# A change to a kernel

A Trainium2 kernel in raw Bass. Each change is traced through the code before it is run; then its result is given, and at the end why.

## The inputs

From the reference program:

~~~python
D_MODEL = 1024
BATCH = 1
SEQ = 128
DEPTH = 2
DEC_BATCH = 1
DEC_SEQ = 512
PAST_LEN = 128
GRID_W = 64
POS_BASE = 10000.0
N_EVEN = (DEPTH + 1) // 2
N_ODD = DEPTH // 2
N_DIR = 2
A_HEADS = 12
A_HEAD_DIM = 64
D_A = A_HEADS * A_HEAD_DIM
DECAY_LORA = 64
AAA_LORA = 64
GATE_LORA = 128
B_GROUPS = 4
B_GROUP_DIM = 64
D_B = B_GROUPS * B_GROUP_DIM
D_C = 512
CONV_WIDTH = 31
D_HEADS = 4
D_HEAD_DIM = 128
D_D = D_HEADS * D_HEAD_DIM
CHUNK = 128
N_EXPERTS = 16
D_EXPERT = 1024
EC_FACTOR = 2
RMS_EPS = 1e-6
LN_EPS = 1e-5
GN_EPS = 64e-5
kernel_name = 'hybrid_rwkv7_fnet_conformer_gmlp_ec_moe_diffusion_step'
~~~

The reference program's inputs, by name, type and shape:

~~~text
x_prompt: float32 [1, 128, 1024]
x_sample: float32 [1, 512, 1024]
state_wkv: float32 [1, 1, 2, 12, 64, 64]
c: float32 [1, 1024]
c_ctx: float32 [1024]
mod_w: float32 [2, 1024, 6144]
mod_b: float32 [2, 6144]
norm_mix: float32 [2, 1024]
norm_ffn: float32 [2, 1024]
final_norm: float32 [1024]
ev_w_in: float32 [1, 1024, 2560]
ev_w_out: float32 [1, 1024, 1024]
ev_mu_rkv: float32 [1, 3, 768]
ev_mu_wag: float32 [1, 3, 1024]
ev_w0: float32 [1, 2, 768]
ev_w1: float32 [1, 2, 1024, 64]
ev_w2: float32 [1, 2, 64, 768]
ev_a0: float32 [1, 2, 768]
ev_a1: float32 [1, 2, 1024, 64]
ev_a2: float32 [1, 2, 64, 768]
ev_g1: float32 [1, 1024, 128]
ev_g2: float32 [1, 128, 768]
ev_k_k: float32 [1, 768]
ev_k_a: float32 [1, 768]
ev_r_k: float32 [1, 12, 64]
ev_gn_w: float32 [1, 768]
ev_gn_b: float32 [1, 768]
od_w_in: float32 [1, 1024, 2048]
od_w_out: float32 [1, 1024, 1024]
od_conv_w: float32 [1, 31, 512]
od_conv_b: float32 [1, 512]
od_cln_g: float32 [1, 512]
od_cln_b: float32 [1, 512]
od_vln_g: float32 [1, 512]
od_vln_b: float32 [1, 512]
od_w_s: float32 [1, 4, 128, 128]
od_b_s: float32 [1, 4, 128]
moe_router: float32 [2, 1024, 16]
moe_router_b: float32 [2, 16]
moe_w_gate: float32 [2, 16, 1024, 1024]
moe_w_up: float32 [2, 16, 1024, 1024]
moe_w_down: float32 [2, 16, 1024, 1024]
~~~

## The kernel

This version passes the check below. Parts that the changes do not touch are left out, as marked.

~~~python
from contextlib import ExitStack, contextmanager
import numpy as np
import concourse.bass as bass
from concourse import mybir
ALU = mybir.AluOpType
ACT = mybir.ActivationFunctionType
AX = mybir.AxisListType
F32 = mybir.dt.float32
F32R = mybir.dt.float32r
U8 = mybir.dt.uint8
U32 = mybir.dt.uint32
P = 128
D = 1024
KC = D // P
NS, NP = 512, 128
T = NS + NP
NT = T // P
ST = NS // P
SEGS = ((0, 0, NS), (1, NS, T))
HP = 6
HD = 64
E = 16
CAPS, CAPP = 2 * NS // E, 2 * NP // E
CAP = CAPS + CAPP
# ... lines 25 to 44 left out
def bcast(ap, axis, n):
    ap = ap.unsqueeze(axis)
    shape = list(ap.shape)
    shape[axis] = n
    return ap.broadcast_to(shape)
def build(nc, t):
    ctx = ExitStack()
    with ctx:
        def sb(name, shape, dt=F32):
            return ctx.enter_context(nc.sbuf_tensor(name, shape, dt))
        lasting, passing = {}, {}
        scope = []
        def sem(name):
            if name.startswith(("slab", "act_done", "dve_done", "pool_done", "sp_done", "pe_done", "swdma")):
                if name not in lasting:
                    lasting[name] = ctx.enter_context(nc.semaphore(name))
                return lasting[name]
            if name not in passing:
                passing[name] = scope[-1].enter_context(nc.semaphore(name))
            return passing[name]
# ... lines 65 to 76 left out
        mod = sb("mod", [P, 2, 6, KC, 2])
        gain = sb("gain", [P, 4, KC, 2])
# ... lines 79 to 82 left out
        tokstat = sb("tokstat", [P, 2, NT])
        route_bias = sb("route_bias", [P, NT, E])
        work = {}
        ps = ctx.enter_context(nc.psum_tensor("ps", [P, 8, 512], F32))
        psf = ps[:, :, :].rearrange("p b n -> p (b n)")
        def pair(q):
            return psf[:, q * 1024:q * 1024 + T]
# ... lines 90 to 141 left out
        def route_add(pe, i, w, src, seg, start=False, stop=False):
# ... lines 143 to 184 left out
        def keep_busy(pe, bank, n):
            for _ in range(n):
                pe.matmul(ps[:, bank, 0:P], ident, ident, start=True, stop=True)
# ... lines 188 to 193 left out
        class Carve:
            def __init__(self, at=0):
                self.at = at
                self.area, self.size = work["area"], work["size"]
            def __call__(self, *shape, parts=P):
                n = int(np.prod(shape))
                ap = self.area[0:parts, self.at:self.at + n]
                self.at += n
                assert self.at <= self.size, self.at
                if len(shape) == 1:
                    return ap
                names = "abcde"[:len(shape)]
                kw = {names[i]: shape[i] for i in range(1, len(shape))}
                return ap.rearrange(f"p ({' '.join(names)}) -> p {' '.join(names)}", **kw)
        ident = C("ident")
        for name in [f"slab{n}" for n in range(8)] + ["slab_free"] + ["act_done", "dve_done", "pool_done", "sp_done", "pe_done"]:
            sem(name)
        act_done, dve_done, pool_done, sp_done = (sem(e + "_done") for e in ("act", "dve", "pool", "sp"))
        @contextmanager
        def mixer_memory(layer):
            with ExitStack() as mem:
# ... lines 215 to 218 left out
                size = 32416
                area = mem.enter_context(nc.sbuf_tensor(f"wk_{layer}", [P, size], F32))
                work.update(area=area, size=size, mix=mix, lora=lora, tables=tables, m8=m8)
# ... lines 222 to 242 stand in the diff
            act.activation(tokstat[:, 0], token_sums(q), ACT.Sqrt, bias=eps[:, 0:1]).then_inc(sem("ms_root"), 1)
# ... lines 244 to 266 left out
        def norm(l, n, prefetch=None):
# ... lines 268 to 302 left out
        def first_weights():
            cv = Carve(PAIR0[0])
            return cv(KC, 3, P), cv(2, P)
        def load_pair0(sp):
            win, w2 = first_weights()
# ... lines 308 to 318 left out
            sp.wait_ge(sem("slab_free"), 1).then_inc(sem("slab_free"), -1)
# ... lines 320 to 331 left out
            last.then_inc(sem("slab_free"), 1)
            if final:
                pe.drain().then_inc(sem("rows_ready"), 1)
        def mod_turn(pe, parts, bank=6):
# ... lines 336 to 343 left out
        def take_mods(dve, a, b, bank=6):
# ... lines 345 to 381 left out
                    sp.sem_inc(sem("slab_free"), RING)
# ... lines 383 to 494 left out
                    def done(*names):
                        act.wait_ge(act_done, 1).then_inc(act_done, -1)
                        for name in names:
                            act.sem_inc(sem(name), 1)
# ... lines 499 to 528 left out
                    def done(n=1):
                        dve.wait_ge(dve_done, n).then_inc(dve_done, -n)
# ... lines 531 to 586 left out
        def even_heads():
# ... lines 588 to 594 left out
            win = ca(KC, 3, P)
# ... lines 596 to 604 left out
            vtok = ca(NT, P)
# ... lines 606 to 608 left out
            lw0 = ca(T)
# ... lines 610 to 614 left out
            stin = ca(2, HD)
# ... lines 616 to 625 stand in the diff
            tri = C("tri").rearrange("p (z n) -> p z n", z=2)
            lv = work["m8"]
# ... lines 628 to 642 left out
            with stage() as block:
# ... lines 644 to 663 left out
                    sp.wait_ge(sem("slab_free"), RING).then_inc(sem("slab_free"), -RING)
# ... lines 665 to 691 left out
                def _(pe):
                    HALF = ((0, HD), (HD, P))
# ... lines 694 to 952 left out
                def _(act):
                    def done(*names):
                        act.wait_ge(act_done, 1).then_inc(act_done, -1)
                        for name in names:
                            act.sem_inc(sem(name), 1)
                    def copy_raw(s, q, *names):
# ... lines 959 to 965 stand in the diff
# ... lines 966 to 1102 left out
                def _(pool):
                    pool.memset(s0, 0.0).then_inc(pool_done, 1)
                    pool.memset(gnv, 0.0).then_inc(pool_done, 1)
                    pool.wait_ge(pool_done, 2).then_inc(pool_done, -2)
# ... lines 1107 to 1113 stand in the diff
                            pool.tensor_copy(out[:, 0:NS + 1:NS], src[:, 1:NS + 2:NS]).then_inc(pool_done, 1)
                            pool.tensor_copy(out[:, NS - 1:T:NP], src[:, NS - 2:T - 1:NP]).then_inc(pool_done, 1)
# ... lines 1116 to 1126 left out
                def _(dve):
                    def done(n=1):
                        dve.wait_ge(dve_done, n).then_inc(dve_done, -n)
# ... lines 1130 to 1140 left out
                    def decay(z, lw=lw):
# ... lines 1142 to 1149 left out
                        dve.tensor_tensor(rel[:, z, :, 1:P + 1], rel[:, z, :, 1:P + 1], bcast(ctr, 2, P), ALU.subtract).then_inc(dve_done, 1)
                        dve.tensor_scalar(rel[:, z, :, 0], ctr, -1.0, None, ALU.mult).then_inc(dve_done, 1)
# ... lines 1152 to 1158 stand in the diff
                        dve.scalar_tensor_tensor(rkv[:, s], out, col("mu", s), src, ALU.mult, ALU.add).then_inc(dve_done, 1)
# ... lines 1160 to 1367 left out
        def out_proj(l):
            with stage() as block:
                @block.sync
# ... lines 1371 to 1376 stand in the diff
                        if m < 2:
                            last = out_chunk(pe, m, HP - 1, False, True)
                        else:
# ... lines 1380 to 1383 left out
                            if m == 4:
# ... lines 1385 to 1390 stand in the diff
                    sum_and_route_next(pe)
# ... lines 1392 to 1400 left out
                def _(dve):
                    fold_router(dve, l)
                    dve.wait_ge(sem("x_back"), 16).then_inc(sem("x_back"), -16)
                    for m in range(KC):
# ... lines 1405 to 1407 left out
                        for r, a, b in SEGS:
                            dve.scalar_tensor_tensor(x[:, m, a:b], pair(OUT_AT[m])[:, a:b], mod[:, l, 2, m, r:r + 1], x[:, m, a:b], ALU.mult, ALU.add).then_inc(dve_done, 1)
# ... lines 1410 to 1500 stand in the diff
                        dve.wait_ge(dve_done, n).then_inc(dve_done, -n)
# ... lines 1502 to 1512 left out
                    dve.tensor_reduce(mx, aff, AX.X, ALU.add).then_inc(dve_done, 1)
                    done()
# ... lines 1515 to 1556 stand in the diff
            XS = (xs0, xs1)
            GATE, UP, DOWN = range(3)
            MATRICES = ((GATE, 0), (UP, 0), (GATE, 1), (UP, 1), (DOWN, 0), (DOWN, 1))
            def bank_of(kind, ee):
                return 4 * ee + (0 if kind == GATE else 2)
            def across(b):
                return ps[:, b:b + 2].rearrange("p b (c s) -> p (b c) s", c=4)[:, :, 0:CAP]
            def spread(b):
                return psf[:, b * 512:b * 512 + NSP]
            def turned_hid(b):
# ... lines 1567 to 1577 stand in the diff
                            sp.wait_ge(sem("slab_free"), 1).then_inc(sem("slab_free"), -1)
                            load_raw(sp, l, i, n)
                        for n in range(RAW):
                            sp.wait_ge(sem("slab_free"), 1).then_inc(sem("slab_free"), -1)
                            load_raw(sp, l, i + 1, n)
# ... lines 1583 to 1589 stand in the diff
                @block.gpsimd
                def _(pool):
# ... lines 1592 to 1604 stand in the diff
                    pool.sem_inc(sem("ys0_free"), 1)
                    pool.sem_inc(sem("ys1_free"), 1)
                    for i in range(E // 2):
                        for ee in range(2):
# ... lines 1609 to 1614 stand in the diff
                            pool.indirect_dma_start(t["ysum"][:, :], bass.IndirectOffsetOnAxis(idx[:, e:e + 1], 0), ys[:, ee], None,
                                                    compute_op=ALU.add).then_inc(sem("swdma_y"), 16)
# ... lines 1617 to 1623 left out
                    pool.wait_ge(sem("ys1_free"), 1).then_inc(sem("ys1_free"), -1)
# ... lines 1625 to 1635 stand in the diff
                        return last
# ... lines 1637 to 1643 stand in the diff
                        return last
# ... lines 1645 to 1655 left out
                                last.then_inc(sem("slab_free"), 1)
# ... lines 1657 to 1661 left out
                        last.then_inc(sem("xs_turned"), 1)
                    def turn_hid(ee):
                        pe.wait_ge(sem("hid_ready"), 1).then_inc(sem("hid_ready"), -1)
                        for k in range(NSP // P):
                            last = pe.transpose(ps[:, 4 * ee + k // 4, (k % 4) * P:(k % 4 + 1) * P], hid[:, k * P:(k + 1) * P], ident)
# ... lines 1667 to 1673 stand in the diff
                        matrix(0, lambda: turn_xs(1))
                        pe.wait_ge(sem("y0_read"), 1).then_inc(sem("y0_read"), -1)
                        matrix(1)
                        pe.wait_ge(sem("xs_ready"), 1).then_inc(sem("xs_ready"), -1)
# ... lines 1678 to 1684 left out
                    pe.wait_ge(sem("xs_ready"), 1).then_inc(sem("xs_ready"), -1)
# ... lines 1686 to 1699 left out
                    keep_busy(pe, 0, 6)
                    sum_x(pe, 1)
# ... lines 1702 to 1711 stand in the diff
                        for q in range(2):
                            act.activation(ys[0:CAPS, ee, 512 * q:512 * q + 512], ps[64 * q:64 * q + CAPS, bank_of(DOWN, ee)], ACT.Copy).then_inc(act_done, 1)
# ... lines 1714 to 1721 left out
                    def copy_hid(ee):
                        act.wait_ge(sem("samples_turned"), 1).then_inc(sem("samples_turned"), -1)
                        act.activation(hid_slots(XS[ee])[0], turned_hid(4 * ee)[0], ACT.Copy).then_inc(sem("hT_ready"), 1)
# ... lines 1725 to 1738 stand in the diff
# ... lines 1739 to 1743 left out
# ... lines 1744 to 1752 stand in the diff
                            dve.wait_ge(dve_done, 1).then_inc(dve_done, -1)
                            for k, (a, b) in enumerate(((0, 512), (512, NSP))):
                                dve.scalar_tensor_tensor(hid[:, a:b], th[:, a:b], half[:, ee, k:k + 1], spread(bank_of(UP, ee))[:, a:b], ALU.mult, ALU.mult).then_inc(dve_done, 1)
                            dve.wait_ge(dve_done, 2).then_inc(dve_done, -2)
# ... lines 1757 to 1772 stand in the diff
                    for m in range(KC):
# ... lines 1774 to 1777 left out
# ... lines 1778 to 1802 stand in the diff
            sq = cv(2, T)
            root = cv(T)
# ... lines 1805 to 1808 left out
            B, A, V_, U = 4, 0, 12, 8
            turned = lambda q: (q + 1) % 3
            place = lambda q: pair(turned(q) if q < 3 else q)
# ... lines 1812 to 1815 left out
# ... lines 1816 to 1828 stand in the diff
# ... lines 1829 to 1835 left out
                    def tile(m, by, ready):
# ... lines 1837 to 1843 stand in the diff
                        for (a, b), s in zip(both, src):
# ... lines 1845 to 1866 left out
                    for c in range(KC):
                        pe.wait_ge(sem("h_sample"), 1).then_inc(sem("h_sample"), -1)
# ... lines 1869 to 1875 stand in the diff
                    tile(A, "dve", "tile_a")
# ... lines 1877 to 1921 left out
                    where = (2, 0, 1)
# ... lines 1923 to 2038 left out
                def _(dve):
# ... lines 2040 to 2059 left out
                    def taps(c, first, last):
                        for k in range(first, last):
                            src = xp[:, c, k:k + WO]
                            to = acc[:, c] if k % 2 == 0 else acc2
# ... lines 2064 to 2088 left out
                    def scale(dst, tag, c):
# ... lines 2090 to 2127 left out
                    for c in range(4):
# ... lines 2129 to 2134 stand in the diff
                            dve.scalar_tensor_tensor(x[:, m, a:b], place(out_place(m))[:, a:b], mod[:, 1, 2, m, r:r + 1], x[:, m, a:b], ALU.mult, ALU.add).then_inc(dve_done, 1)
# ... lines 2136 to 2157 stand in the diff
    p = np.arange(P)
# ... lines 2159 to 2167 left out
    two = np.eye(2)
# ... lines 2169 to 2172 left out
    row = np.concatenate([np.sin(ar), np.cos(ar)]).reshape(4, P, 8).transpose(1, 0, 2)
# ... lines 2174 to 2185 left out
        same = (si // (2 * b) == ti // (2 * b)) & (si // b != ti // b)
# ... lines 2187 to 2191 left out
        both = np.stack([np.cos(a), np.sin(a)], axis=1) / np.sqrt(n * 64.0)
# ... lines 2193 to 2195 left out
def kernel(**inputs):
# ... lines 2197 to 2229 left out
    t["hrow"] = nc.dram_tensor("hrow", (T, D), F32).ap()
    t["xsave"] = nc.dram_tensor("xsave", (D, T), F32).ap()
    t["ysum"] = nc.dram_tensor("ysum", (T, D), F32).ap()
# ... lines 2233 to 2237 left out
~~~

## The check

Each version is built for the chip and then run in the instruction-level simulator with its race detector on. The run must end, and the outputs must be finite and agree with the reference within bounds. A version can fail by a data race, a semaphore race, a deadlock, NaN or inf, wrong values, a read of memory that it has not written, or a refusal by the build. The simulator fills memory that was never written with NaN and refuses most reads of bytes that still belong to an earlier tile.

## Change 1, to the kernel above

~~~diff
--- before.py
+++ after.py
@@ -222,21 +222,26 @@
                 yield
                 work.clear()
         RAW = 6
+        raw = nc.alloc_sbuf_tensor_at("raw", [P, RAW, 4, D], F32, offset=nc.sbuf_usable_end // 32 * 32 - RAW * 4 * D * 4)
+        LOW, HIGH = 7968, 7968 + 4 * 4 * D
+        def slot(l, n):
+            return (n + 2 * l) % RAW
         @contextmanager
         def expert_memory(layer):
             with ExitStack() as mem:
                 def tile(name, shape, dt=F32):
                     work[name] = mem.enter_context(nc.sbuf_tensor(f"{name}_{layer}", shape, dt))
-                tile("raw", [P, RAW, 4, D])
                 tile("xs0", [P, KC, CAPS + 32])
                 tile("xs1", [P, KC, CAPS + 32])
                 tile("rows", [P, NT, D])
                 tile("diag", [P, 2, KC, P])
-                tile("shift", [P, 2, D])
+                tile("low", [P, 2560])
                 tile("idx", [CAP, E + 2], U32)
-                tile("pick", [48, CAPS], U32)
+                tile("pick", [80, CAPS], U32)
+                tile("idx_a", [CAPS, E], U32)
+                tile("first_wins", [CAPS, E], U8)
                 tile("val", [CAP, E + 2])
-                work.update(area=work["raw"][:, RAW - 1:].rearrange("p a c n -> p (a c n)"), size=4 * D)
+                work.update(area=work["low"], size=2560)
                 yield
                 work.clear()
         def root_rates(act, q=3):
@@ -616,10 +621,10 @@
             sout = ca(2, HD)
             stmp = ca(2, P)
             ecc = ca(2, NT)
-            raw, shf, rkv, kk = x[:, 0:2], x[:, 2:4], x[:, 4:7], x[:, 7]
+            proj, shf, rkv, kk = x[:, 0:2], x[:, 2:4], x[:, 4:7], x[:, 7]
             lw = (lw0, kk)
-            icl = (raw[:, 0], shf[:, 0])
-            ysb, yc, ysq, root, gate = raw[:, 0], raw[:, 1], lw0, rkv[:, 1], shf[:, 1]
+            icl = (proj[:, 0], shf[:, 0])
+            ysb, yc, ysq, root, gate = proj[:, 0], proj[:, 1], lw0, rkv[:, 1], shf[:, 1]
             place = (1, 0, 1)
             headones = C("headones")
             eye64 = C("eye64")
@@ -959,7 +964,7 @@
                         act.wait_ge(sem("e_ready"), 1).then_inc(sem("e_ready"), -1)
                         if s == VV:
                             act.wait_ge(sem("r_shifted"), 1).then_inc(sem("r_shifted"), -1)
-                        act.activation(raw[:, place[s]], pair(q), ACT.Copy).then_inc(act_done, 1)
+                        act.activation(proj[:, place[s]], pair(q), ACT.Copy).then_inc(act_done, 1)
                         done("raw_ready", "e_read", *names)
                     def decay_tanh(z, lw=lw, q=None):
                         if z == 0:
@@ -1107,7 +1112,7 @@
                     pool.sem_inc(sem("s0_zero"), 1)
                     with pool.Fori(0, HP) as i:
                         for s in (K, Q, VV):
-                            src, out = raw[:, place[s]], shf[:, place[s]]
+                            src, out = proj[:, place[s]], shf[:, place[s]]
                             pool.wait_ge(sem("raw_ready"), 1).then_inc(sem("raw_ready"), -1)
                             pool.tensor_tensor(out[:, 1:T - 1], src[:, 0:T - 2], src[:, 2:T], ALU.add).then_inc(pool_done, 1)
                             pool.wait_ge(pool_done, 1).then_inc(pool_done, -1)
@@ -1152,7 +1157,7 @@
                         done(2)
                         dve.sem_inc(sem("rel_ready"), 1)
                     def shift(s):
-                        src, out = raw[:, place[s]], shf[:, place[s]]
+                        src, out = proj[:, place[s]], shf[:, place[s]]
                         dve.wait_ge(sem("shf_ready"), 1).then_inc(sem("shf_ready"), -1)
                         dve.scalar_tensor_tensor(out, out, 0.5, src, ALU.mult, ALU.subtract).then_inc(dve_done, 1)
                         done()
@@ -1371,6 +1376,10 @@
                 def _(sp):
                     load_router(sp, l)
                     sp.dma_start(x[:, :, :], t["xsave"].rearrange("(c p) n -> p c n", p=P)).then_inc(sem("x_back"), 16)
+                    load_raw(sp, l, 0, 0)
+                    sp.wait_ge(sem("first_out_used"), 1).then_inc(sem("first_out_used"), -1)
+                    for n in range(1, RAW):
+                        load_raw(sp, l, 0, n)
                 @block.tensor
                 def _(pe):
                     for m in range(KC):
@@ -1385,6 +1394,8 @@
                                 sum_router(pe)
                             for c in range(KC):
                                 last = out_chunk(pe, m, c, c == 0, c == KC - 1)
+                                if m == 2 and c == 0:
+                                    last.then_inc(sem("first_out_used"), 1)
                         last.then_inc(sem("out_ready"), 1)
                         if m == KC - 2:
                             sum_and_route_first(pe)
@@ -1410,91 +1421,96 @@
                         dve.wait_ge(dve_done, 2).then_inc(dve_done, -2)
                         dve.sem_inc(sem("out_read"), 1)
                         dve.sem_inc(sem("x_ready"), 1)
-        def norm_route(l, prefetch):
+        def norm_route(l):
             idx, val, pick, hrow = work["idx"], work["val"], work["pick"], work["rows"]
-            diag, shift = work["diag"], work["shift"]
+            diag, idx_a, first_wins = work["diag"], work["idx_a"][:, :], work["first_wins"][:, :]
             cv = Carve()
+            zero = cv(D)
             aff = cv(NT, E)
             lg = cv(NT, E)
             mx = cv(NT)
             warm = cv(1)
-            left = cv(NS, parts=48)
-            vi = cv(2, CAPS, parts=48)
+            HALF_N = NS // 2
+            left = cv(3, HALF_N, parts=80)
+            vi = cv(2, CAPS, parts=80)
+            turned_vi = cv(2, CAPS, parts=80)
             m8v = vi[:, 1]
-            zero = cv(D)
+            A, B, PR = slice(0, E), slice(32, 32 + E), slice(64, 64 + E)
             with stage() as block:
                 @block.sync
                 def _(sp):
-                    prefetch(sp)
-                    sp.wait_ge(sem("zero_ready"), 1).then_inc(sem("zero_ready"), -1)
+                    if l == 1:
+                        load_raw(sp, l, 0, RAW - 2)
                     for tt in range(NT):
-                        sp.dma_start(t["ysum"][tt * P:(tt + 1) * P, :], zero).then_inc(sem("rows_out"), 16)
-                    for tt in range(NT):
-                        sp.wait_ge(sem("hrow_ready"), 1).then_inc(sem("hrow_ready"), -1)
+                        sp.wait_ge(sem("hrow_ready"), 2).then_inc(sem("hrow_ready"), -2)
                         sp.dma_start(t["hrow"][tt * P:(tt + 1) * P, :], hrow[:, tt]).then_inc(sem("rows_out"), 16)
-                    sp.wait_ge(sem("rows_out"), 32 * NT).then_inc(sem("rows_out"), -32 * NT)
                 @block.gpsimd
                 def _(pool):
-                    pool.memset(zero, 0.0).then_inc(pool_done, 1)
+                    for r in range(2):
+                        pool.tensor_tensor(diag[:, r], bcast(ident, 1, KC), bcast(gain[:, 2 * l + 1, :, r], 2, P), ALU.mult).then_inc(sem("diag_ready"), 1)
+                        if r == 0:
+                            pool.memset(left[:, 0], -1.0).then_inc(sem("left_ready"), 1)
                     pool.memset(idx[:, E:], 0).then_inc(pool_done, 1)
                     pool.memset(val[:, E:], 0.0).then_inc(pool_done, 1)
-                    pool.memset(left, -1.0).then_inc(pool_done, 1)
-                    pool.memset(vi, 0.0).then_inc(pool_done, 1)
-                    pool.wait_ge(pool_done, 5).then_inc(pool_done, -5)
-                    pool.sem_inc(sem("zero_ready"), 1)
-                    pool.sem_inc(sem("left_ready"), 1)
-                    for r in range(2):
-                        pool.tensor_tensor(diag[:, r], bcast(ident, 1, KC), bcast(gain[:, 2 * l + 1, :, r], 2, P), ALU.mult).then_inc(sem("diag_ready"), 1)
-                    pool.wait_ge(sem("shift_kept"), 4).then_inc(sem("shift_kept"), -4)
-                    for tt in range(NT):
-                        pool.wait_ge(sem("hrow_scaled"), 2).then_inc(sem("hrow_scaled"), -2)
-                        pool.tensor_tensor(hrow[:, tt], hrow[:, tt], shift[:, tt // ST], ALU.add).then_inc(sem("hrow_ready"), 1)
+                    pool.memset(zero, 0.0).then_inc(pool_done, 1)
+                    pool.wait_ge(pool_done, 3).then_inc(pool_done, -3)
+                    pool.wait_ge(sem("rows_out"), 16 * NT).then_inc(sem("rows_out"), -16 * NT)
+                    pool.wait_ge(sem("idx_ready"), 1).then_inc(sem("idx_ready"), -1)
+                    for ee in range(2):
+                        fetch_rows(pool, ee, ee)
                 @block.tensor
                 def _(pe):
-                    def turn_shift(n):
-                        for k in range(4):
-                            last = pe.matmul(ps[:, n, k * P:(k + 1) * P], bcast(mod[:, l, 3, 4 * (n % 2) + k, n // 2], 1, P), ident, start=True, stop=True)
-                        last.then_inc(sem("turned"), 1)
                     def turn_x(n):
                         tt = n // 2
-                        pe.wait_ge(sem("turned_read"), 1).then_inc(sem("turned_read"), -1)
+                        if n == 0 or n == 2 * ST:
+                            pe.wait_ge(sem("diag_ready"), 1).then_inc(sem("diag_ready"), -1)
+                        if n >= 4:
+                            pe.wait_ge(sem("turned_read"), 1).then_inc(sem("turned_read"), -1)
                         for k in range(4):
                             c = 4 * (n % 2) + k
                             last = pe.matmul(ps[:, n % 4, k * P:(k + 1) * P], x[:, c, tt * P:(tt + 1) * P], diag[:, tt // ST, c], start=True, stop=True)
                         last.then_inc(sem("turned"), 1)
-                    for n in range(4):
-                        turn_shift(n)
+                    keep_busy(pe, 4, 7)
+                    turn_x(0)
+                    turn_x(1)
                     pe.wait_ge(sem("aff_ready"), 1).then_inc(sem("aff_ready"), -1)
-                    for tt in range(ST):
-                        pe.transpose(ps[0:E, 5, tt * P:(tt + 1) * P], aff[:, tt], ident)
-                    pe.matmul(ps[32:32 + E, 6, 0:P], aff[:, ST], ident, start=True, stop=True, tile_position=(0, 32)).then_inc(sem("affT_ready"), 1)
-                    pe.wait_ge(sem("diag_ready"), 2).then_inc(sem("diag_ready"), -2)
-                    for n in range(10):
+                    for tt in range(2):
+                        last = pe.matmul(ps[B, 6, tt * P:(tt + 1) * P], aff[:, 2 + tt], ident, start=True, stop=True, tile_position=(0, 32))
+                    last.then_inc(sem("second_turned"), 1)
+                    pe.matmul(ps[PR, 4, 0:P], aff[:, ST], ident, start=True, stop=True, tile_position=(0, 64))
+                    for tt in range(2):
+                        last = pe.transpose(ps[A, 5, tt * P:(tt + 1) * P], aff[:, tt], ident)
+                    last.then_inc(sem("first_turned"), 1)
+                    for n in range(2, 2 * NT):
                         turn_x(n)
                     pe.wait_ge(sem("turned_read"), 4).then_inc(sem("turned_read"), -4)
+                    keep_busy(pe, 0, 14)
                     pe.wait_ge(sem("picked"), 1).then_inc(sem("picked"), -1)
                     for k in range(2):
-                        pe.transpose(ps[0:CAPS, 4, k * E:(k + 1) * E], vi[0:E, k], ident[0:E, 0:E])
-                        last = pe.matmul(ps[CAPS:CAP, 4, k * E:(k + 1) * E], vi[32:32 + E, k, 0:CAPP], ident[32:32 + E, 32:32 + E], start=True, stop=True, tile_position=(32, 64))
+                        pe.matmul(ps[0:CAPS, 4, k * E:(k + 1) * E], vi[A, k], ident[A, A], start=True, stop=True)
+                        pe.matmul(ps[0:CAPS, 5, k * E:(k + 1) * E], turned_vi[B, k], ident[B, B], start=True, stop=True, tile_position=(32, 0))
+                        last = pe.matmul(ps[CAPS:CAP, 4, k * E:(k + 1) * E], vi[PR, k, 0:CAPP], ident[PR, PR], start=True, stop=True, tile_position=(64, 64))
                     last.then_inc(sem("chosen_ready"), 1)
+                    keep_busy(pe, 0, 6)
                 @block.scalar
                 def _(act):
                     act.activation(tokstat[:, 0], route_sums()[:, :, E], ACT.Sqrt, bias=eps[:, 0:1]).then_inc(sem("ms_root"), 1)
                     act.activation(warm, eps[:, 0:1], ACT.Exp)
                     act.wait_ge(sem("lg_ready"), 1).then_inc(sem("lg_ready"), -1)
                     act.activation(aff, lg, ACT.Exp).then_inc(sem("exp_done"), 1)
-                    for n in range(4):
-                        act.wait_ge(sem("turned"), 1).then_inc(sem("turned"), -1)
-                        act.activation(shift[:, n // 2, 512 * (n % 2):512 * (n % 2) + 512], ps[:, n], ACT.Copy).then_inc(act_done, 1)
+                    def kept():
                         act.wait_ge(act_done, 1).then_inc(act_done, -1)
                         act.sem_inc(sem("turned_read"), 1)
-                        act.sem_inc(sem("shift_kept"), 1)
-                    for n in range(10):
+                        act.sem_inc(sem("hrow_ready"), 1)
+                    act.wait_ge(sem("second_turned"), 1).then_inc(sem("second_turned"), -1)
+                    act.wait_ge(sem("left_ready"), 1).then_inc(sem("left_ready"), -1)
+                    act.activation(left[B, 0], ps[B, 6, 0:HALF_N], ACT.Copy).then_inc(sem("second_left"), 1)
+                    for n in range(2 * NT):
                         act.wait_ge(sem("turned"), 1).then_inc(sem("turned"), -1)
-                        act.activation(hrow[:, n // 2, 512 * (n % 2):512 * (n % 2) + 512], ps[:, n % 4], ACT.Identity, scale=tokstat[:, 1, n // 2:n // 2 + 1]).then_inc(act_done, 1)
-                        act.wait_ge(act_done, 1).then_inc(act_done, -1)
-                        act.sem_inc(sem("turned_read"), 1)
-                        act.sem_inc(sem("hrow_scaled"), 1)
+                        act.activation(hrow[:, n // 2, 512 * (n % 2):512 * (n % 2) + 512], ps[:, n % 4], ACT.Copy, scale=tokstat[:, 1, n // 2:n // 2 + 1]).then_inc(act_done, 1)
+                        if n:
+                            kept()
+                    kept()
                 @block.vector
                 def _(dve):
                     def done(n=1):
@@ -1515,42 +1531,67 @@
                     dve.reciprocal(mx, mx).then_inc(dve_done, 1)
                     done()
                     dve.tensor_tensor(aff, aff, bcast(mx, 2, E), ALU.mult).then_inc(sem("aff_ready"), 1)
-                    dve.wait_ge(sem("left_ready"), 1).then_inc(sem("left_ready"), -1)
-                    dve.wait_ge(sem("affT_ready"), 1).then_inc(sem("affT_ready"), -1)
-                    dve.tensor_copy(left[0:E], ps[0:E, 5]).then_inc(dve_done, 1)
-                    dve.tensor_copy(left[32:32 + E, 0:NP], ps[32:32 + E, 6, 0:P]).then_inc(dve_done, 1)
+                    dve.wait_ge(sem("first_turned"), 1).then_inc(sem("first_turned"), -1)
+                    dve.wait_ge(sem("second_left"), 1).then_inc(sem("second_left"), -1)
+                    dve.tensor_copy(left[A, 0], ps[A, 5, 0:HALF_N]).then_inc(dve_done, 1)
+                    dve.tensor_copy(left[PR, 0, 0:NP], ps[PR, 4, 0:NP]).then_inc(dve_done, 1)
                     done(2)
+                    def at(n):
+                        return (80 if n < CAPP // 8 else 32 + E), slice(8 * n, 8 * n + 8)
+                    def where(n):
+                        top, k = at(n)
+                        dve.max_index(pick[0:top, k], m8v[0:top, k], left[0:top, n % 3]).then_inc(dve_done, 1)
                     for n in range(CAPS // 8):
-                        top = 48 if n < CAPP // 8 else E
-                        at = slice(8 * n, 8 * n + 8)
-                        dve.max(m8v[0:top, at], left[0:top]).then_inc(dve_done, 1)
-                        done()
-                        dve.max_index(pick[0:top, at], m8v[0:top, at], left[0:top]).then_inc(dve_done, 1)
+                        top, k = at(n)
+                        dve.max(m8v[0:top, k], left[0:top, n % 3]).then_inc(sem("found"), 1)
+                        if n:
+                            where(n - 1)
+                        dve.wait_ge(sem("found"), 1).then_inc(sem("found"), -1)
                         if n < CAPS // 8 - 1:
-                            dve.match_replace(left[0:top], m8v[0:top, at], left[0:top], -1.0).then_inc(dve_done, 1)
-                            done()
-                        done()
-                    dve.tensor_copy(vi[0:E, 0], pick[0:E]).then_inc(dve_done, 1)
-                    dve.tensor_scalar(vi[32:32 + E, 0, 0:CAPP], pick[32:32 + E, 0:CAPP], float(NS), None, ALU.add).then_inc(dve_done, 1)
+                            dve.match_replace(left[0:top, (n + 1) % 3], m8v[0:top, k], left[0:top, n % 3], -1.0).then_inc(sem("without"), 1)
+                            dve.wait_ge(sem("without"), 1).then_inc(sem("without"), -1)
+                    where(CAPS // 8 - 1)
+                    done(CAPS // 8)
+                    dve.tensor_copy(vi[A, 0], pick[A]).then_inc(dve_done, 1)
+                    dve.tensor_scalar(turned_vi[B, 0], pick[B, ::-1], float(HALF_N), None, ALU.add).then_inc(dve_done, 1)
+                    dve.tensor_copy(turned_vi[B, 1], m8v[B, ::-1]).then_inc(dve_done, 1)
+                    dve.tensor_scalar(vi[PR, 0, 0:CAPP], pick[PR, 0:CAPP], float(NS), None, ALU.add).then_inc(dve_done, 1)
+                    done(4)
+                    dve.sem_inc(sem("picked"), 1)
+                    got = ps[0:CAP, 4:6, 0:2 * E].rearrange("p h (k e) -> p h k e", k=2)
+                    dve.wait_ge(sem("chosen_ready"), 1).then_inc(sem("chosen_ready"), -1)
+                    dve.tensor_copy(val[0:CAPS, 0:E], got[0:CAPS, 0, 1]).then_inc(dve_done, 1)
+                    dve.tensor_copy(idx[0:CAPS, 0:E], got[0:CAPS, 1, 0]).then_inc(dve_done, 1)
+                    dve.tensor_copy(idx_a, got[0:CAPS, 0, 0]).then_inc(dve_done, 1)
+                    dve.tensor_copy(idx[CAPS:CAP, 0:E], got[CAPS:CAP, 0, 0]).then_inc(dve_done, 1)
+                    dve.tensor_scalar(val[CAPS:CAP, 0:E], got[CAPS:CAP, 0, 1], 0.5, None, ALU.mult).then_inc(dve_done, 1)
+                    done(5)
+                    dve.tensor_tensor(first_wins, val[0:CAPS, 0:E], got[0:CAPS, 1, 1], ALU.is_ge).then_inc(dve_done, 1)
+                    done()
+                    dve.copy_predicated(idx[0:CAPS, 0:E], first_wins, idx_a).then_inc(dve_done, 1)
+                    dve.tensor_tensor(val[0:CAPS, 0:E], val[0:CAPS, 0:E], got[0:CAPS, 1, 1], ALU.max).then_inc(dve_done, 1)
                     done(2)
-                    dve.sem_inc(sem("picked"), 1)
-                    dve.wait_ge(sem("chosen_ready"), 1).then_inc(sem("chosen_ready"), -1)
-                    dve.tensor_copy(idx[:, 0:E], ps[0:CAP, 4, 0:E]).then_inc(dve_done, 1)
-                    dve.tensor_scalar(val[:, 0:E], ps[0:CAP, 4, E:2 * E], 0.5, None, ALU.mult).then_inc(dve_done, 1)
-                    done(2)
+                    dve.sem_inc(sem("idx_ready"), 1)
+                    dve.tensor_scalar(val[0:CAPS, 0:E], val[0:CAPS, 0:E], 0.5, None, ALU.mult).then_inc(dve_done, 1)
+                    done()
         def load_raw(sp, l, i, n):
             name, ee = (("moe_w_gate", 0), ("moe_w_up", 0), ("moe_w_gate", 1), ("moe_w_up", 1), ("moe_w_down", 0), ("moe_w_down", 1))[n // 2]
             w = t[name][l].rearrange("(q e) (k c p) n -> q e k p c n", e=2, k=2, p=P)
             src = w[i, ee, n % 2] if isinstance(i, int) else w[bass.ds(i, 1), ee, n % 2].rearrange("a p c n -> p (a c) n")
-            sp.dma_start(work["raw"][:, n % RAW], src).then_inc(sem(f"slab{n % RAW}"), 16)
+            sp.dma_start(raw[:, slot(l, n)], src).then_inc(sem(f"slab_raw{slot(l, n)}"), 16)
+        def fetched_rows():
+            return h[:, :, :].rearrange("p c n -> p (c n)")[0:CAP, 2 * D:4 * D].rearrange("p (e n) -> p e n", e=2)
+        def fetch_rows(pool, ee, e):
+            idx = work["idx"]
+            pool.indirect_dma_start(fetched_rows()[:, ee], None, t["hrow"][:, :], bass.IndirectOffsetOnAxis(idx[:, e:e + 1], 0)).then_inc(sem(f"swdma_x{ee}"), 16)
         def experts(l):
-            raw, xs0, xs1, rows, idx, val = (work[k] for k in ("raw", "xs0", "xs1", "rows", "idx", "val"))
+            xs0, xs1, rows, idx, val = (work[k] for k in ("xs0", "xs1", "rows", "idx", "val"))
             NSP = 512 + 256
             ys = rows[0:CAP, 0:2]
             hf = h[:, :, :].rearrange("p c n -> p (c n)")
             hid = hf[:, 0:NSP]
             th = hf[:, D:D + NSP]
-            xtok = hf[0:CAP, 2 * D:4 * D].rearrange("p (e n) -> p e n", e=2)
+            xtok = fetched_rows()
             half = hf[:, 4 * D:4 * D + 4].rearrange("p (e s) -> p e s", s=2)
             vals = hf[:, 4 * D + 4:4 * D + 4 + 2 * (E + 2)].rearrange("p (e s) -> p e s", s=2)
             total = rows
@@ -1567,11 +1608,15 @@
                 return ps[:, b].rearrange("p (j h t) -> p j h t", j=4, h=2), ps[:, b + 1, 0:256].rearrange("p (k g t) -> p k g t", k=2, g=4)
             def hid_slots(xs):
                 return xs[:, :, 0:CAPS].rearrange("p (h j) t -> p j h t", h=2), xs[:, :, CAPS:].rearrange("p (g k) t -> p k g t", g=4)
+            zero = Carve()(D)
             with stage() as block:
                 @block.sync
                 def _(sp):
                     sp.wait_ge(sem("first_rows"), 1).then_inc(sem("first_rows"), -1)
-                    load_raw(sp, l, 0, RAW - 1)
+                    if l == 1:
+                        load_raw(sp, l, 0, RAW - 1)
+                    for tt in range(NT):
+                        sp.dma_start(t["ysum"][tt * P:(tt + 1) * P, :], zero).then_inc(sem("swdma_zero"), 16)
                     sp.wait_ge(sem("slab_free"), 1).then_inc(sem("slab_free"), -1)
                     with sp.Fori(0, E // 2 - 1) as i:
                         for n in range(RAW, 12):
@@ -1583,7 +1628,11 @@
                     for n in range(RAW, 12):
                         sp.wait_ge(sem("slab_free"), 1).then_inc(sem("slab_free"), -1)
                         load_raw(sp, l, E // 2 - 1, n)
-                    sp.wait_ge(sem("slab_free"), RAW - 1).then_inc(sem("slab_free"), 1 - RAW)
+                    if l == 0:
+                        load_odd(sp)
+                        sp.wait_ge(sem("slab_free"), RAW - 5).then_inc(sem("slab_free"), 5 - RAW)
+                    else:
+                        sp.wait_ge(sem("slab_free"), RAW - 1).then_inc(sem("slab_free"), 1 - RAW)
                     sp.wait_ge(sem("all_added"), 1).then_inc(sem("all_added"), -1)
                     for q in range(4):
                         sp.dma_start(total[:, :, q * 256:(q + 1) * 256], t["ysum"].rearrange("(t p) n -> p t n", p=P)[:, :, q * 256:(q + 1) * 256]).then_inc(sem(f"total{q}"), 16)
@@ -1592,13 +1641,11 @@
                     fetched = [l * (E // 2 + 1) * 16] * 2
                     added = l * E * 16
                     def fetch(ee, e):
-                        pool.indirect_dma_start(xtok[:, ee], None, t["hrow"][:, :], bass.IndirectOffsetOnAxis(idx[:, e:e + 1], 0)).then_inc(sem(f"swdma_x{ee}"), 16)
+                        fetch_rows(pool, ee, e)
                     def here(ee):
                         fetched[ee] += 16
                         pool.wait_ge(sem(f"swdma_x{ee}"), fetched[ee])
                         pool.sem_inc(sem(f"xtok{ee}"), 1)
-                    fetch(0, 0)
-                    fetch(1, 1)
                     here(0)
                     here(1)
                     pool.sem_inc(sem("first_rows"), 1)
@@ -1609,6 +1656,8 @@
                             pool.wait_ge(sem(f"xtok{ee}_free"), 1).then_inc(sem(f"xtok{ee}_free"), -1)
                             fetch(ee, 2 * i + 2 + ee)
                             here(ee)
+                        if i == 0:
+                            pool.wait_ge(sem("swdma_zero"), 16 * NT).then_inc(sem("swdma_zero"), -16 * NT)
                         for ee in range(2):
                             pool.wait_ge(sem(f"ys{ee}_ready"), 1).then_inc(sem(f"ys{ee}_ready"), -1)
                             e = 2 * i + ee
@@ -1625,11 +1674,12 @@
                 @block.tensor
                 def _(pe):
                     def slab_in(m, k):
-                        pe.wait_ge(sem(f"slab{(2 * m + k) % RAW}"), 16).then_inc(sem(f"slab{(2 * m + k) % RAW}"), -16)
+                        name = f"slab_raw{slot(l, 2 * m + k)}"
+                        pe.wait_ge(sem(name), 16).then_inc(sem(name), -16)
                     def samples(m, c):
                         kind, ee = MATRICES[m]
                         for to in (0, 64):
-                            last = pe.matmul(ps[to:to + CAPS, bank_of(kind, ee)], XS[ee][:, c, 0:CAPS], raw[:, (2 * m + c // 4) % RAW, c % 4, 8 * to:8 * to + 512],
+                            last = pe.matmul(ps[to:to + CAPS, bank_of(kind, ee)], XS[ee][:, c, 0:CAPS], raw[:, slot(l, 2 * m + c // 4), c % 4, 8 * to:8 * to + 512],
                                              start=c == 0, stop=c == KC - 1, tile_position=(0, to))
                             if c == 0 and to == 0 and m % 2 == 0:
                                 last.then_inc(sem("slab_free"), 1)
@@ -1637,7 +1687,7 @@
                     def prompts(m, c):
                         kind, ee = MATRICES[m]
                         for to in range(0, P, 32):
-                            last = pe.matmul(ps[to:to + 32, bank_of(kind, ee) + 1, 0:256], XS[ee][:, c, CAPS:], raw[:, (2 * m + c // 4) % RAW, c % 4, 8 * to:8 * to + 256],
+                            last = pe.matmul(ps[to:to + 32, bank_of(kind, ee) + 1, 0:256], XS[ee][:, c, CAPS:], raw[:, slot(l, 2 * m + c // 4), c % 4, 8 * to:8 * to + 256],
                                              start=c == 0, stop=c == KC - 1, tile_position=(0, to))
                             if c == 0 and to == 0 and m % 2 == 1:
                                 last.then_inc(sem("slab_free"), 1)
@@ -1667,7 +1717,7 @@
                             if k == 3:
                                 last.then_inc(sem("samples_turned"), 1)
                         last.then_inc(sem("prompts_turned"), 1)
-                    keep_busy(pe, 7, 18)
+                    keep_busy(pe, 7, 12)
                     turn_xs(0)
                     with pe.Fori(0, E // 2) as i:
                         pe.wait_ge(sem("xs_ready"), 1).then_inc(sem("xs_ready"), -1)
@@ -1702,10 +1752,6 @@
                     turn_sums(pe)
                 @block.scalar
                 def _(act):
-                    def copy_xs(ee):
-                        act.wait_ge(sem("xs_turned"), 1).then_inc(sem("xs_turned"), -1)
-                        act.sem_inc(sem(f"xtok{ee}_free"), 1)
-                        act.activation(XS[ee][:, :, 0:CAP], across(4 * ee), ACT.Copy).then_inc(sem("xs_ready"), 1)
                     def take_y(ee):
                         act.wait_ge(sem("acc_ready"), 1).then_inc(sem("acc_ready"), -1)
                         act.wait_ge(sem(f"ys{ee}_free"), 1).then_inc(sem(f"ys{ee}_free"), -1)
@@ -1725,14 +1771,10 @@
                     def two_experts(first):
                         if not first:
                             take_y(1)
-                        copy_xs(1)
                         for ee in range(2):
                             tanh_gate(ee)
                             copy_hid(ee)
                         take_y(0)
-                        copy_xs(0)
-                    act.wait_ge(sem("pads_zero"), 1).then_inc(sem("pads_zero"), -1)
-                    copy_xs(0)
                     act.sem_inc(sem("y0_read"), 1)
                     act.sem_inc(sem("y1_read"), 1)
                     two_experts(True)
@@ -1744,9 +1786,17 @@
                     copy_sums(act)
                 @block.vector
                 def _(dve):
+                    def shift_xs(ee):
+                        dve.wait_ge(sem("xs_turned"), 1).then_inc(sem("xs_turned"), -1)
+                        dve.sem_inc(sem(f"xtok{ee}_free"), 1)
+                        for r, a, b in ((0, 0, CAPS), (1, CAPS, CAP)):
+                            dve.tensor_tensor(XS[ee][:, :, a:b], across(4 * ee)[:, :, a:b], bcast(mod[:, l, 3, :, r], 2, b - a), ALU.add).then_inc(dve_done, 1)
+                        dve.wait_ge(dve_done, 2).then_inc(dve_done, -2)
+                        dve.sem_inc(sem("xs_ready"), 1)
                     def two_experts(which):
                         dve.tensor_copy(half, vals[:, which]).then_inc(dve_done, 1)
                         dve.wait_ge(dve_done, 1).then_inc(dve_done, -1)
+                        shift_xs(1)
                         for ee in range(2):
                             dve.wait_ge(sem("tanh_ready"), 1).then_inc(sem("tanh_ready"), -1)
                             dve.scalar_tensor_tensor(th, th, 1.0, spread(bank_of(GATE, ee)), ALU.add, ALU.mult).then_inc(dve_done, 1)
@@ -1757,16 +1807,17 @@
                             dve.sem_inc(sem("hid_ready"), 1)
                             dve.wait_ge(sem("prompts_turned"), 1).then_inc(sem("prompts_turned"), -1)
                             dve.tensor_copy(hid_slots(XS[ee])[1], turned_hid(4 * ee)[1]).then_inc(sem("hT_ready"), 1)
+                        shift_xs(0)
                     dve.memset(vals, 0.0).then_inc(dve_done, 1)
                     for xs in XS:
                         dve.memset(xs[:, :, CAPS:], 0.0).then_inc(dve_done, 1)
                     dve.wait_ge(dve_done, 3).then_inc(dve_done, -3)
-                    dve.sem_inc(sem("pads_zero"), 1)
                     for q in range(2):
                         dve.tensor_copy(vals[64 * q:64 * q + CAPS, :, 0], val[0:CAPS]).then_inc(dve_done, 1)
                     for q in range(4):
                         dve.tensor_copy(vals[32 * q:32 * q + CAPP, :, 1], val[CAPS:CAP]).then_inc(dve_done, 1)
                     dve.wait_ge(dve_done, 6).then_inc(dve_done, -6)
+                    shift_xs(0)
                     two_experts(slice(0, 2))
                     with dve.Fori(0, E // 2 - 1) as i:
                         two_experts(bass.ds(2 * i + 2, 2))
@@ -1778,25 +1829,28 @@
                         dve.sem_inc(sem("sum_read"), 1)
                         dve.sem_inc(sem("x_ready"), 1)
         def load_odd(sp):
-            for q in (1, 0, 3, 2):
-                sp.dma_start(odd_weights()[:, q], t["od_w_in"][:, q * 512:(q + 1) * 512].rearrange("(c p) n -> p c n", p=P)).then_inc(sem(f"slab{4 + q}"), 16)
-        def odd_weights():
-            return Carve(4 * T)(4, KC, 512)
+            for q in ODD_AT:
+                sp.wait_ge(sem("slab_free"), 1).then_inc(sem("slab_free"), -1)
+                sp.dma_start(odd_weights(q), t["od_w_in"][:, q * 512:(q + 1) * 512].rearrange("(c p) n -> p c n", p=P)).then_inc(sem(f"slab{4 + q}"), 16)
+        ODD_AT = (1, 0, 3, 2)
+        def odd_weights(q):
+            return raw[:, ODD_AT.index(q)].rearrange("p k n -> p (k n)").rearrange("p (c n) -> p c n", c=KC)
         def odd_mixer():
             PADW = 15
             W = T + 4 * PADW
             WO = W - 2 * PADW
             OFF = NS + 2 * PADW
             mix = work["mix"]
-            win = odd_weights()
-            wout = win[:, 0:2].rearrange("p q c n -> p (q c n)").rearrange("p (q c n) -> p q c n", q=4, c=KC)
+            win = [odd_weights(q) for q in range(4)]
+            wout = raw[:, 0:2].rearrange("p s k n -> p (s k n)").rearrange("p (q c n) -> p q c n", q=4, c=KC)
             cv = Carve()
             vn = cv(4, T)
-            cv = Carve(4 * T + 4 * KC * 512)
             xp = cv(4, W)
+            vtok = cv(NT, 512)
+            assert cv.at <= LOW
+            cv = Carve(HIGH)
             acc = cv(4, WO)
             acc2 = cv(WO)
-            vtok = cv(NT, 512)
             ws = cv(4, P)
             bs = cv(4, P, parts=1)
             th = cv(2, T)
@@ -1816,13 +1870,15 @@
             with stage() as block:
                 @block.sync
                 def _(sp):
-                    load_odd(sp)
                     sp.dma_start(ws, t["ws"].rearrange("p (h n) -> p h n", h=4)).then_inc(sem("ws_in"), 16)
                     sp.dma_start(bs, t["bs"].rearrange("a (h n) -> a h n", h=4)).then_inc(sem("ws_in"), 16)
                     load_router(sp, 1)
                     sp.wait_ge(sem("ab_done"), 1).then_inc(sem("ab_done"), -1)
                     for q in range(4):
                         sp.dma_start(wout[:, q], t["od_w_out"][:, q * 256:(q + 1) * 256].rearrange("(c p) n -> p c n", p=P)).then_inc(sem("wout_in"), 16)
+                    sp.wait_ge(sem("mixers_done"), 1).then_inc(sem("mixers_done"), -1)
+                    for n in range(4):
+                        load_raw(sp, 1, 0, n)
                 @block.tensor
                 def _(pe):
                     reader = []
@@ -1837,7 +1893,7 @@
                         q = take(by)
                         for a, b in both:
                             for c in range(KC):
-                                last = pe.matmul(place(q)[:, a:b], win[:, m // 4, c, m % 4 * P:(m % 4 + 1) * P], h[:, c, a:b], start=c == 0, stop=c == KC - 1)
+                                last = pe.matmul(place(q)[:, a:b], win[m // 4][:, c, m % 4 * P:(m % 4 + 1) * P], h[:, c, a:b], start=c == 0, stop=c == KC - 1)
                         last.then_inc(sem(ready), 1)
                     def mean(c, src, tag):
                         pe.wait_ge(sem(tag + "_in"), 1).then_inc(sem(tag + "_in"), -1)
@@ -1869,7 +1925,7 @@
                         pe.wait_ge(sem("h_prompt"), 1).then_inc(sem("h_prompt"), -1)
                         for m, q in zip((B, B + 1), first):
                             for a, b in both:
-                                last = pe.matmul(place(q)[:, a:b], win[:, m // 4, c, m % 4 * P:(m % 4 + 1) * P], h[:, c, a:b], start=c == 0, stop=c == KC - 1)
+                                last = pe.matmul(place(q)[:, a:b], win[m // 4][:, c, m % 4 * P:(m % 4 + 1) * P], h[:, c, a:b], start=c == 0, stop=c == KC - 1)
                             if c == KC - 1:
                                 last.then_inc(sem("tile_b"), 1)
                     pe.wait_ge(sem("slab4"), 16).then_inc(sem("slab4"), -16)
@@ -2129,6 +2185,7 @@
                         scale(cd, "c", c)
                     for c in range(4):
                         mix_c(c)
+                    dve.sem_inc(sem("mixers_done"), 1)
                     for m in range(KC):
                         dve.wait_ge(sem("out_ready"), 1).then_inc(sem("out_ready"), -1)
                         for r, a, b in SEGS:
@@ -2136,22 +2193,17 @@
                         dve.wait_ge(dve_done, 2).then_inc(dve_done, -2)
                         dve.sem_inc(sem("dve_read"), 1)
                         dve.sem_inc(sem("x_ready"), 1)
-        def fill(l):
-            def go(sp):
-                for n in range(RAW - 1):
-                    load_raw(sp, l, 0, n)
-            return go
         with mixer_memory(0):
             opening()
             even_heads()
             out_proj(0)
         with expert_memory(0):
-            norm_route(0, fill(0))
+            norm_route(0)
             experts(0)
         with mixer_memory(1):
             odd_mixer()
         with expert_memory(1):
-            norm_route(1, fill(1))
+            norm_route(1)
             experts(1)
             norm(None, None)
 def _constants():
~~~

### Trace

1. Inventory.
   - `raw` becomes one fixed tensor [P,6,4,1024]. `slot(l,n)` is added, and `expert_memory` tiles are resized.
   - `even_heads` renames `raw` to `proj`.
   - `out_proj` loads slots early, gated by `first_out_used`.
   - `norm_route` splits samples into halves A, B and prompts PR, drops the shift, and fetches the first rows.
   - `load_raw` moves to `slab_raw*`.
   - `experts` zeroes `ysum` (`swdma_zero`), calls `load_odd`, and moves `copy_xs` from ScalarE to VectorE as `shift_xs`.
   - `odd_mixer` re-carves its area and adds `mixers_done`.

2. Geometry of `raw`: 6*4*1024*4 = 98304 bytes at the top of SBUF. In the mixer, `area` is 32416 floats, or 129664 bytes. LOW = 7968 and HIGH = 24352 differ by exactly 16384 floats, which is slots 0..3. Below LOW stand `vn` 2560, `xp` 4*700 = 2800 and `vtok` 2560, in all 7920 <= 7968. The alignment needs `area` to end 320 to 512 bytes below the usable end. The preceding allocations are left out, so this cannot be added up; the constants are consistent with it.

3. Expert tiles: xs 1536, rows 5120, diag 2048, low 2560, the small ones about 180 floats, together near 45.8 KB below `raw`. The old set held raw's 96 KiB plus about as much again, so the persistent part was at most about 67 KB. With about 112 KiB below `raw`, the new set fits.

4. Carve of 2560 in `norm_route`: 1024+80+80+5+1+768+128+128 = 2214. In `experts`, `Carve()(D)` is again floats 0..1023 of `low`, the bytes that `pool.memset(zero, 0.0)` filled and waited on with `pool_done` 3. Does the final `norm(None, None)` need more than 2560? Its lines are left out.

5. Tokens of `slab_free`, layer 0: 96 signals; the first is a dummy consumed alone, 90 serve refills, and 5 remain. `load_odd` takes 4 and `RAW - 5` = 1 is taken after. Tokens 91..94 say slabs 90..93 are finished, slots 0..3. `ODD_AT.index(q)` puts q=1,0,3,2 into slots 0,1,2,3 in that order. The counts and slots agree. The odd loads signal `slab4..7`, no longer shared with raw loads.

6. Layer 1: `slot(1,n)` = (n+2)%6. n=0..3 go to slots 2,3,4,5 after `mixers_done`; `wout` holds slots 0,1. n=4 goes to slot 0 in `norm_route(1)`, n=5 to slot 1 in `experts(1)`, both after the odd stage. The sp queue has passed `mixers_done`, signalled after the last `mix_c`, before slots 2,3 are overwritten, so `win` is finished. Slots 4,5 cover everything from HIGH. Does anything there live past `mix_c(3)`? The printed output loop uses `place`, `mod`, `x` only; the ends of `mix_c` and the squares of x are left out.

7. `out_proj(0)`: slot 0 loads at once, 1..5 after matmul m=2, c=0. TensorE matmuls complete in order, so m=0 and m=1 are finished then. Where the output weights lie is left out, and this is a real exposure.

8. `norm_route` on TensorE: `turned_read` is waited for at n=4..9 (6) and 4 at the end; ScalarE gives 9 inside the loop plus the last `kept()`, 10. `diag_ready` is taken at n=0 and n=8, one each. `kept()` at n waits for one `act_done` with two activations outstanding. Can a later one meet it? The Trainium skill's PSUM page says the ScalarE queue is strict FIFO, so the first count is activation n-1, whose bank is the one released. `hrow_ready` 2 per tile is right.

9. PSUM banks: keep_busy 4; B to bank 6, PR to 4, A to 5; turns in 0..3. ScalarE copies bank 6 after `second_turned`; VectorE reads 4 and 5 after `first_turned`, which follows the PR matmul. TensorE returns to 4 and 5 only after `picked`. Final matmuls: A and PR share bank 4 in different quadrants (0..63 and 64..79), B is in bank 5. The early `keep_busy(pe, 4, 7)` would collide only if `route_sums()` were in bank 4, whose line is left out.

10. `left`: the memset of 80 partitions gives `left_ready`; ScalarE waits, writes B, signals `second_left`; VectorE then writes A and PR. Round n=0: max reads buffer 0, replace writes buffer 1 for 80 partitions. n=1: reads 1, writes 2 (80). n=2: top 48, `where(1)` reads buffer 1 for 80, replace writes buffer 0, last read by `where(0)`. That one was issued before replace(1), whose `without` was awaited. n=7: no replace, then `where(7)`. `where` is issued 8 times, `done(8)`. No unwritten row is read: B columns 16..63 come from top 48, PR uses only 0..15.

11. Values: A sorted descending against B reversed, the larger of A[i] and B[63-i], is the top 64 of 512. `idx` defaults to B's index plus 256, and `copy_predicated` puts A's where A >= B. `val` is multiplied by 0.5 after `done(2)`. Prompt indices add 512 and values are halved. Operands start at partitions 0, 32 or 64, and each VectorE instruction has at most one PSUM input.

12. `Identity` became `Copy` with a [P,1] scale. The skill's ScalarE page gives scale as a pointer operand and Copy as a function with its own operand handling; no printed rule forbids the form.

13. Rows: Pool waits for `rows_out` 80 and `idx_ready`, then fetches into h at `2*D`. `here` still counts 9 fetches per layer (144). `swdma_zero` 80 is awaited at i=0 before the first scatter-add, and sp issues those stores with no dependence on that scatter.

14. `shift_xs`: `across` [P,8,64] or [P,8,16] plus `mod[:, l, 3, :, r]` broadcast, added after the transpose, equals the old row shift. Pads stay zero since columns 80..95 are not written. Calls for ee=0 are 1+8 = 9, for ee=1 are 8, as with `copy_xs`. Could VectorE overwrite XS0 while the down matmul reads it, now that `take_y(0)` no longer precedes? That depends on where `turn_xs(0)` is issued, left out; the shown `matrix(0, lambda: turn_xs(1))` follows the last down matrix in TensorE order, which closes ee=1. For deadlock: shift(1) needs only `turn_xs(1)`, issued after `xs_ready` from shift(0). No cycle appears.

15. Weighing: slots, tokens, banks and values all close in the printed lines. The riskiest access is the raw loads laid over live mixer memory; `first_out_used`, `ab_done` and `mixers_done` are the lines that order it, with some extents unseen. The forecast is that the version passes.

Verdict before the run: it passes the check (chance of passing: 73 in 100).

### Result

The version passed the check. It also gave the right result on a Trainium2 chip.

## Why change 1 passed

A near version failed with a data race:

~~~text
PsumBankConflict: PSUM bank conflict (core 0): PE WRITE(ps) and the earlier PE WRITE(ps) both use PSUM bank 4, partitions 0-31, and nothing orders them: the earlier instruction is PE instruction #6056 and engine PE is only synchronized with PE instructions through #6041. PSUM collision: two Tensor Engine matmuls from different row tiles (stationary operands at SBUF partitions 0 and 32, tiling mode 32x64) write the same PSUM bank quadrant (partitions 0-63 and 0-63) without ordering. The PE array runs different row tiles of one tiling mode concurrently; on trn2 this is NRT error 1004 (PSUM_COLLISION) at 4 or more fp32 columns per matmul and silently wrong sums at 1-2 columns.
[cut]
~~~

From that version to this one:

~~~diff
--- before.py
+++ after.py
@@ -1489,5 +1489,5 @@
                     for k in range(2):
                         pe.matmul(ps[0:CAPS, 4, k * E:(k + 1) * E], vi[A, k], ident[A, A], start=True, stop=True)
-                        pe.matmul(ps[0:CAPS, 4, (2 + k) * E:(3 + k) * E], turned_vi[B, k], ident[B, B], start=True, stop=True, tile_position=(32, 0))
+                        pe.matmul(ps[0:CAPS, 5, k * E:(k + 1) * E], turned_vi[B, k], ident[B, B], start=True, stop=True, tile_position=(32, 0))
                         last = pe.matmul(ps[CAPS:CAP, 4, k * E:(k + 1) * E], vi[PR, k, 0:CAPP], ident[PR, PR], start=True, stop=True, tile_position=(64, 64))
                     last.then_inc(sem("chosen_ready"), 1)
@@ -1559,5 +1559,5 @@
                     done(4)
                     dve.sem_inc(sem("picked"), 1)
-                    got = ps[0:CAP, 4, 0:4 * E].rearrange("p (h k e) -> p h k e", h=2, k=2)
+                    got = ps[0:CAP, 4:6, 0:2 * E].rearrange("p h (k e) -> p h k e", k=2)
                     dve.wait_ge(sem("chosen_ready"), 1).then_inc(sem("chosen_ready"), -1)
                     dve.tensor_copy(val[0:CAPS, 0:E], got[0:CAPS, 0, 1]).then_inc(dve_done, 1)
~~~

The easiest place to break is the gather of the picks in `norm_route`. `vi[A, k]` has its stationary operand at partition 0 and `turned_vi[B, k]` at partition 32, so they are different row tiles, and both outputs cover partitions 0 to 63.

The Trainium skill's PSUM page says two TensorE writes from different row tiles of one tiling mode into one bank and quadrant collide. Its tensor-engine page says such tiles run concurrently, although matmuls start and complete in program order. Different columns do not help.

The near version wrote the second group to `ps[0:CAPS, 4, (2 + k) * E:(3 + k) * E]`. The message names bank 4, row tiles 0 and 32, partitions 0-63 twice, and no ordering. No wait stands between these matmuls; that they are the reported pair follows from the message and the two lines that differ.

Here the line is `pe.matmul(ps[0:CAPS, 5, k * E:(k + 1) * E], turned_vi[B, k], ...)`, and `got` reads `ps[0:CAP, 4:6, 0:2 * E]` to match. The third matmul, from row 64, shares bank 4 but writes partitions 64 to 79, another quadrant. The k=1 matmuls repeat the same banks, each bank and quadrant being written by one row tile only. `chosen_ready` rides on the last matmul, and matmuls complete in program order, so VectorE reads after all six.

The trace in hindsight. The forecast was right. Step 9 came nearest: it put A and PR in different quadrants of bank 4 and B in bank 5, but never named the row-tile rule that bank 5 satisfies.

Step 3, "about 180 floats": 18+64+16+4+18 = 120. Its "the new set fits" does not follow: the old set, 10852 floats besides `raw`, bounds the persistent part only at about 71,100 bytes of about 212,800, and that and 45536 together exceed the about 112 KiB below `raw`. The build need not refuse such an overlap, since `raw` has a fixed offset and the mixer's `area` is laid over it on purpose; it is the passing run that shows no harmful one.

Step 14, "Pads stay zero since columns 80..95 are not written": `hid_slots(XS[ee])[1]` covers `xs[:, :, CAPS:]`, columns 64 to 95, and VectorE copies into it.

Steps 2, 4, 6, 7, 9 and 14 leaned on left-out lines. The result settles the overlay on mixer memory, the final `norm` area, the `Copy` scale of step 12 and the reuse of XS0.

To carry over. When small matmuls are packed into one PSUM bank, compare the start partitions of their stationary operands: different row tiles of one tiling mode need different banks or different output quadrants, or a wait or an explicit drain between them, and separate columns are not enough.
